# A change to a kernel

A Trainium2 kernel in Tile. Each change is traced through the code before it is run; then its result is given, and at the end why.

## The inputs

From the reference program:

~~~python
D_MODEL = 1024
BATCH = 1
SEQ = 256
DEPTH = 2
GRID_W = 64
CTX_LEN = 256
N_MIXERS = 2
D_FF = 4 * D_MODEL
CONV_WIDTH = 31
CONV_DIM = D_MODEL
MLSTM_INNER = 2 * D_MODEL
MLSTM_HEADS = 4
MLSTM_HEAD_DIM = MLSTM_INNER // MLSTM_HEADS
QKV_CONV_WIDTH = 5
CHUNK = 128
N_A = (DEPTH + 1) // 2
N_B = DEPTH // 2
ALPHA = (2 * DEPTH) ** 0.25
BETA = (8 * DEPTH) ** -0.25
LN_EPS = 1e-5
kernel_name = 'hybrid_conformer_mlstm_dit_block'
_drawn_inputs = setup_inputs
def setup_inputs(seed: int = 0) -> dict:
    key = jax.random.key(seed)
    ks = iter(jax.random.split(key, 48))
    def nrm(shape, scale):
        return jax.random.normal(next(ks), shape, jnp.float32) * scale
    D, E, H = D_MODEL, MLSTM_INNER, MLSTM_HEADS
    i_bias = nrm((N_B, 2, H), 0.1)
    f_bias = jnp.linspace(3.0, 6.0, H)[None, None, :] + nrm((N_B, 2, H), 0.1)
    b_gate = jnp.concatenate([i_bias[:, 0], f_bias[:, 0], i_bias[:, 1], f_bias[:, 1]], axis=-1)
    return {
        'x': nrm((BATCH, SEQ, D), 1.0),
        'c': nrm((BATCH, D), 1.0),
        'ctx': nrm((BATCH, CTX_LEN, D), 1.0),
        'c_ctx': nrm((D,), 1.0),
        'ada_w': nrm((DEPTH, D, 6 * D), 0.5 * D ** -0.5),
        'ada_b': nrm((DEPTH, 6 * D), 0.02),
        'ln1_g': 1.0 + nrm((DEPTH, D), 0.05),
        'ln1_b': nrm((DEPTH, D), 0.02),
        'ln2_g': 1.0 + nrm((DEPTH, D), 0.05),
        'ln2_b': nrm((DEPTH, D), 0.02),
        'mlp_w1': nrm((DEPTH, D, D_FF), D ** -0.5),
        'mlp_w2': nrm((DEPTH, D_FF, D), BETA * D_FF ** -0.5),
        'conv_w_pw1': nrm((N_A, D, 2 * CONV_DIM), D ** -0.5),
        'conv_b_pw1': nrm((N_A, 2 * CONV_DIM), 0.02),
        'conv_w_dw': nrm((N_A, CONV_WIDTH, CONV_DIM), CONV_WIDTH ** -0.5),
        'conv_b_dw': nrm((N_A, CONV_DIM), 0.02),
        'conv_ln_g': 1.0 + nrm((N_A, CONV_DIM), 0.05),
        'conv_ln_b': nrm((N_A, CONV_DIM), 0.02),
        'conv_w_pw2': nrm((N_A, CONV_DIM, D), BETA * CONV_DIM ** -0.5),
        'conv_b_pw2': nrm((N_A, D), 0.02),
        'ml_w_up': nrm((N_B, D, 2 * E), D ** -0.5),
        'ml_w_conv': nrm((N_B, QKV_CONV_WIDTH, E), QKV_CONV_WIDTH ** -0.5),
        'ml_b_conv': nrm((N_B, E), 0.02),
        'ml_w_q': nrm((N_B, E, E), E ** -0.5),
        'ml_w_k': nrm((N_B, E, E), E ** -0.5),
        'ml_w_v': nrm((N_B, E, E), E ** -0.5),
        'ml_w_gate': nrm((N_B, 3 * E, 4 * H), (3 * E) ** -0.5),
        'ml_b_gate': b_gate,
        'ml_w_o': nrm((N_B, E, 2 * E), E ** -0.5),
        'ml_b_o': nrm((N_B, 2 * E), 0.02),
        'ml_gn_g': 1.0 + nrm((N_B, E), 0.05),
        'ml_skip': 1.0 + nrm((N_B, E), 0.05),
        'ml_w_down': nrm((N_B, E, D), BETA * E ** -0.5),
    }
def setup_inputs(seed=0):
    import zlib
    import numpy as np
    out = dict(_drawn_inputs(seed))
    spreads = {}
    factors = {'ada_b': 3.146,
     'conv_b_pw1': 8.0,
     'conv_b_dw': 8.0,
     'conv_ln_g': 8.0,
     'conv_ln_b': 22.548,
     'conv_b_pw2': 8.0,
     'ml_b_conv': 8.0,
     'ml_b_o': 25.839,
     'ml_gn_g': 28.757,
     'ml_skip': 27.235}
    for name, (base, spread) in spreads.items():
        noise = np.random.default_rng([zlib.crc32(name.encode()), seed]).standard_normal(out[name].shape)
        drawn = base * np.exp(spread * noise) if base else spread * noise
        out[name] = __import__('jax').numpy.asarray(drawn.astype(out[name].dtype))
    for name, factor in factors.items():
        out[name] = (out[name] * factor).astype(out[name].dtype)
    return out
~~~

## The kernel

This version passes the check below. Parts that the changes do not touch are left out, as marked.

~~~python
from contextlib import ExitStack
import concourse.bass as bass
import concourse.tile as tile
from concourse import mybir
from concourse.masks import make_identity, make_lower_triangular, make_upper_triangular
from concourse._compat import with_exitstack
F32 = mybir.dt.float32
F32R = mybir.dt.float32r
BF16 = mybir.dt.bfloat16
I32 = mybir.dt.int32
AF = mybir.ActivationFunctionType
ALU = mybir.AluOpType
P = 128
D = 1024
DT = D // P
E = 2048
ET = E // P
FF = 4096
T = 512
C = 256
H = 4
DH = E // H
NTAP = 31
L = 128
QTAP = 5
ALPHA = 4.0 ** 0.25
EPS = 1e-5
NEG = -1e30
NW = 4
class Z:
    fd = [3, 6, 7]
    wq0 = 2
    pin0 = True
    nsilu = 2
    nz = 1
    pre4 = 1
    kw2 = 2
    preX = 1
# ... lines 39 to 45 stand in the diff
    ("ln1_g1", DT), ("ln1_b1", DT), ("ln2_g1", DT), ("ln2_b1", DT),
    ("b_pw1", 16), ("cln_g", DT), ("cln_b", DT), ("b_pw2", DT),
    ("b_conv", ET), ("w_conv", ET * QTAP), ("gn_g", ET), ("skip", ET),
    ("b_gate", 64),
]
_OFF = {}
_n = 0
for _name, _w in _VECS:
    _OFF[_name] = (_n, _w)
    _n += _w
NV = _n
SIN = [0.04908738521150206, -1.9713259752628328e-05, 2.375024666952367e-09, -1.362541721690793e-13,
# ... lines 58 to 64 stand in the diff
    con = ctx.enter_context(tc.tile_pool(name="con", bufs=1))
    wp = ctx.enter_context(tc.tile_pool(name="wp", bufs=1))
    tp = ctx.enter_context(tc.tile_pool(name="tp", bufs=1))
    xp = ctx.enter_context(tc.tile_pool(name="xp", bufs=1))
    pp = ctx.enter_context(tc.tile_pool(name="pp", bufs=1, space=PSUM))
    dp = ctx.enter_context(tc.tile_pool(name="dp", bufs=1, space=bass.MemoryType.DRAM))
    uid = [0]
    def nm(s):
        uid[0] += 1
        return f"{s}_{uid[0]}"
    def tmp(tag, dt=F32):
        return tp.tile([P, T], dt, tag=tag, name=nm(tag), bufs={"E": 4, "S": 2, "L": 2, "F": 1}[tag])
    def maker(pool, tag, bufs):
        def make(dt=F32):
            return pool.tile([P, T], dt, tag=tag, name=nm(tag), bufs=bufs)
        return make
    X = maker(xp, "x", DT)
    def psum(tag="mm"):
        return pp.tile([P, 512], F32, tag=tag, name=nm(tag), bufs={"mm": 3, "ln": 2, "fl": 1, "cv": 2}[tag])
    phase = []
    def open_pool(name):
        cm = tc.tile_pool(name=name, bufs=1)
        phase.append(cm)
        return cm.__enter__()
    def close_pool():
        phase.pop().__exit__(None, None, None)
    vecs = con.tile([P, NV], F32, name="vecs")
    nc.sync.dma_start(vecs, vecs_d)
    def V(name, i=0, n=1):
        o = _OFF[name][0]
        return vecs[:, o + i:o + i + n]
# ... lines 96 to 98 left out
    ident = con.tile([P, P], F32, name="ident")
    make_identity(nc, ident)
    ones = con.tile([P, P], F32, name="ones")
    nc.vector.memset(ones, 1.0)
    inv_h = con.tile([P, P], F32, name="inv_h")
    nc.vector.memset(inv_h, 1.0 / DH)
    inv_c = con.tile([P, 1], F32, name="inv_c")
    nc.vector.memset(inv_c, 1.0 / D)
    eps = con.tile([P, 1], F32, name="eps")
    nc.vector.memset(eps, EPS)
    fold = con.tile([P, 16], F32, name="fold")
    nc.vector.tensor_tensor(fold, ident[:, 0:16], ident[:, 32:48], op=ALU.add)
    for j in (2, 3):
        nc.vector.tensor_tensor(fold, fold, ident[:, 32 * j:32 * j + 16], op=ALU.add)
    foldg = con.tile([P, 16], F32, name="foldg")
    nc.vector.tensor_tensor(foldg, ident[:, 0:16], ident[:, 16:32], op=ALU.add)
    for j in range(2, 8):
        nc.vector.tensor_tensor(foldg, foldg, ident[:, 16 * j:16 * j + 16], op=ALU.add)
    def raw_load(src):
        raw = wp.tile([P, 2048], F32, tag="raw", name=nm("raw"), bufs=3)
        nc.sync.dma_start(raw[:, :src.shape[-1]], src)
        return raw
    def split(hi, lo, src):
        c = nc.scalar.copy(hi, src)
        nc.vector.tensor_tensor(lo, src, hi.bitcast(F32), op=ALU.subtract)
        return c.ins
    anchors = []
    def split_w(src, make=None):
        n = src.shape[-1]
        if make is not None:
            his, los = [], []
            for i in range(0, n, T):
                his.append(make(F32R))
                los.append(make(F32R))
                split(his[-1], los[-1], src[:, i:i + T])
            return his, los
        hi = wp.tile([P, 1024], F32R, tag="wh", name=nm("wh"), bufs=NW)[:, :n]
        lo = wp.tile([P, 1024], F32R, tag="wl", name=nm("wl"), bufs=NW)[:, :n]
        anchors.append(split(hi, lo, src))
        return hi, lo
    pin = [False]
    def mm3(ps, wh, wl, xh, xl, start, stop):
        a = nc.tensor.matmul(ps, wh, xh, start=start, stop=False)
        if pin[0]:
            tc.keep_in_program_order(a)
        nc.tensor.matmul(ps, wh, xl, start=False, stop=False)
        nc.tensor.matmul(ps, wl, xh, start=False, stop=stop)
    def mm3t(ps, xh, xl, wh, wl, start, stop):
        nc.tensor.matmul(ps, xh, wh, start=start, stop=False)
        nc.tensor.matmul(ps, xl, wh, start=False, stop=False)
        nc.tensor.matmul(ps, xh, wl, start=False, stop=stop)
    def kcol(w, kt):
        if isinstance(w[0], list):
            w, kt = (w[0][kt // 4], w[1][kt // 4]), kt % 4
        return w[0][:, kt * P:(kt + 1) * P], w[1][:, kt * P:(kt + 1) * P]
    def gemm(*a, **k):
        for _ in gemm_steps(*a, **k):
            pass
    def gemm_steps(w_ap, groups, rhs, n, epi, ko=0, pre=None):
# ... lines 158 to 163 left out
        pre = pre or {}
        raws = {}
        if ko:
            ws, pss = [], []
# ... lines 168 to 180 left out
        for gi, g in enumerate(groups):
# ... lines 182 to 184 left out
            pss = {m: psum()[:, :n] for m in ms}
            for kh in range(kh_n):
                raw = raws.get(g)
                for m in ms:
                    w = pre.get((g, kh, m))
                    if w is None:
                        if raw is None:
                            raw = raw_load(w_ap[g, kh])
# ... lines 193 to 201 left out
        for _ in gemm2_steps(*a, **k):
            pass
    def gemm2_steps(w_ap, groups, rhs, order, epi, keep, ko=0, pre=None):
        ws = dict(pre or {})
        raws = {}
# ... lines 207 to 213 left out
        for i, (s, sl) in enumerate(order):
            r = [(h_[:, sl], l_[:, sl]) for h_, l_ in rhs] if not isinstance(rhs, dict) else rhs[s]
            k0 = ko if i == 0 else 0
            if k0:
                pss = [psum("mm" if m < 3 else "cv")[:, :C] for m in range(k0)]
# ... lines 219 to 240 left out
    ada = [con.tile([P, 48, 2], F32, name=f"ada{l}") for l in range(2)]
    def ada_mm(ps, blocks, v=0, first=True, last=True):
        for kt in range(DT):
# ... lines 244 to 248 left out
    def ada_fold(sb, n, nu=1, tag="fl"):
        tr = psum(tag)
# ... lines 251 to 254 left out
    def ada_load(u):
        ts = []
        for half in range(2):
            raw = raw_load(ada_w[u, half])
            ts += [raw[:, i * 512:(i + 1) * 512] for i in range(4)]
        return ts
    class Ada:
        def __init__(self, u0, nu):
            self.u0, self.nu, self.n = u0, nu, 0
        def mm(self):
# ... lines 265 to 272 left out
        def end(self):
            nu, o = self.nu, _OFF["ada_b0"][0] + 4 * self.u0
            tr = ada_fold(self.sb, 512, nu)
# ... lines 276 to 298 left out
    def ad(l, s, which):
        i = ["sh1", "sc1", "g1", "sh2", "sc2", "g2"].index(which)
        return ada[l][:, i * DT:(i + 1) * DT, s]
    def comb(l, gname, bname, sc, sh, streams=(0, 1)):
        ca = con.tile([P, 2, DT], F32, name=nm("ca"))
        cb = con.tile([P, 2, DT], F32, name=nm("cb"))
# ... lines 305 to 309 left out
    def alpha_cols(gname, bname):
        t = con.tile([P, 2, DT], F32, name=nm("al"))
        nc.vector.tensor_scalar(t[:, 0, :], VA(gname), ALPHA, None, op0=ALU.mult)
        nc.vector.tensor_scalar(t[:, 1, :], VA(bname), ALPHA, None, op0=ALU.mult)
        return t
    LO, HI = slice(0, C), slice(C, T)
    HALVES = [(0, LO), (1, HI)]
    HALVES_D = [slice(0, 512), slice(512, D)]
    class Norm:
# ... lines 319 to 321 left out
        def add(self, t, pin=False):
# ... lines 323 to 338 left out
        def feed(self, t):
            if len(self.ts) == 4:
                self.mean()
            self.add(t)
            if len(self.ts) > 4:
                for x_ in self.ts[self.i:]:
                    self.shift(x_)
# ... lines 346 to 363 left out
        def finish(self):
            n, nb = self.n, self.n // P
            mu = self.col(self.acc, 1.0 / D)
            ms = self.col(self.s2, 1.0 / D)
            nc.vector.tensor_tensor(mu, mu, self.kc, op=ALU.subtract)
            m2 = con.tile([P, nb], F32, name=nm("lc"))
            nc.vector.tensor_tensor(m2, mu, mu, op=ALU.mult)
            nc.vector.tensor_tensor(ms, ms, m2, op=ALU.subtract)
            nc.scalar.activation(ms, ms, AF.Sqrt, bias=eps)
            rn = con.tile([P, 2 * nb], F32, name=nm("lc"))
            nc.vector.reciprocal(rn[:, :nb], ms)
            nc.vector.scalar_tensor_tensor(rn[:, nb:], mu, -1.0, rn[:, :nb], op0=ALU.mult, op1=ALU.mult)
            outp = []
            for i in range(0, 2 * nb, 4):
                dg = tmp("L")
                nc.vector.tensor_tensor(
                    dg.rearrange("p (b c) -> p b c", b=4),
                    ident.rearrange("p (o c) -> p o c", o=1).broadcast_to([P, 4, P]),
                    rn[:, i:i + 4].rearrange("p (b o) -> p b o", o=1).broadcast_to([P, 4, P]), op=ALU.mult)
                ps = psum("ln")
                nc.tensor.matmul(ps, ones, dg, start=True, stop=True)
                outp += [ps[:, j:j + n] for j in range(0, T, n)]
            self.rstd, self.nmr = outp
        def apply(self, f, sl=slice(None)):
            t = self.ts[f][:, sl]
            nc.vector.tensor_tensor(t, t, self.rstd[:, sl], op=ALU.mult)
            nc.vector.tensor_tensor(t, t, self.nmr[:, sl], op=ALU.add)
            return t
# ... lines 392 to 395 left out
        for _ in range(4):
# ... lines 397 to 401 left out
    def affine_half(hi, lo, src, s, ca, cb, f):
        t = tmp("S")[:, :C]
        for o_ in (hi, t):
            nc.scalar.activation(o_, src, AF.Identity, scale=ca[:, s, f:f + 1], bias=cb[:, s, f:f + 1])
        nc.vector.tensor_tensor(lo, t, hi.bitcast(F32), op=ALU.subtract)
    def affine_split(hi, lo, src, ca, cb, f):
        t = tmp("S")
        for s, sl in HALVES:
# ... lines 410 to 412 left out
        nc.vector.tensor_tensor(lo, t, hi.bitcast(F32), op=ALU.subtract)
    qa = open_pool("qa")
    U = maker(qa, "u", 3 * DT)
# ... lines 416 to 422 left out
    o0 = _OFF["ada_b0"][0]
    st = {}
    def start0(f):
        t = X()
        raw = raw_load(ada0_w[f])
# ... lines 428 to 431 left out
        ps = psum("fl")[:, :2 * P]
# ... lines 433 to 435 left out
        st[f] = wr, sb
    def start1(f):
        tr = ada_fold(st[f][1], 2 * P, tag="ln")
# ... lines 439 to 443 left out
        st[f] = split_w(st[f][0][:, 0:KO0 * P])
# ... lines 445 to 447 left out
    pin[0] = Z.pin0
# ... lines 449 to 455 left out
    pin[0] = False
# ... lines 457 to 483 left out
    for t_ in (tab[:, 0:3 * L], tab[:, 3 * L:5 * L]):
# ... lines 485 to 487 left out
        nc.vector.tensor_tensor(t_, t_, tz, op=ALU.add)
        nc.vector.scalar_tensor_tensor(tz, t_, -1.0, t_, op0=ALU.mult, op1=ALU.max)
        nc.vector.tensor_scalar(t_, tz, -1.0, L / 4, op0=ALU.mult, op1=ALU.add)
        nc.vector.tensor_tensor(sq_, t_, t_, op=ALU.mult)
# ... lines 492 to 494 left out
        nc.vector.scalar_tensor_tensor(t_, tz, SIN[0], t_, op0=ALU.add, op1=ALU.mult)
# ... lines 496 to 508 left out
    for h_ in range(2):
# ... lines 510 to 515 left out
    def gate_w(part, t):
        t3 = t.rearrange("p (k c) -> p k c", c=32)
        raw = raw_load(wg_d[part])
# ... lines 519 to 521 left out
    wgp = [gate_w(0, qa.tile([P, T], F32, name="wgq0")),
           con.tile([P, T], F32, name="wgq").rearrange("p (k c) -> p k c", c=32)]
    nc.gpsimd.memset(wgp[1], 0.0)
    wqs = []
    def wgq_step():
        kt = len(wqs)
# ... lines 528 to 531 left out
        raw = raw_load(wqT[kt])
# ... lines 533 to 544 left out
    A = padp.tile([P, 4, D], F32, name="A")
# ... lines 546 to 548 left out
    def pw1_epi(m, ps):
# ... lines 550 to 557 left out
        tr = psum("ln")
# ... lines 559 to 565 left out
        sl = slice(h * 512, (h + 1) * 512)
# ... lines 567 to 589 left out
        for i, g_ in enumerate((G1, G2)):
# ... lines 591 to 604 left out
    def token_norm(tt):
        mv = con.tile([P, 4], F32, name=nm("mv"))
# ... lines 607 to 613 left out
    def pre_pw2(g):
        raw = raw_load(pw2[g, 0])
# ... lines 616 to 634 left out
    cb = adp.tile([P, 2, D], F32, name="cb")
    hp = open_pool("hidp")
    HD = maker(hp, "hid", 2 * DT)
    lnp = norm_pair(maker(hp, "ln", 3))
    sact = {0: [], 1: []}
    def silu(s):
        for f in range(DT):
            if f % 2 == 0:
                tr = psum("ln")
            xn = tr[:, f % 2 * C:f % 2 * C + C]
# ... lines 645 to 655 left out
    for _ in silu(0):
# ... lines 657 to 659 left out
        nc.vector.tensor_tensor(gb[:, s, :], ad(0, s, "g1"), VA("b_pw2"), op=ALU.mult)
    for s, sl in HALVES:
# ... lines 662 to 665 left out
    def ln1_half(s, sl):
        lnp[s].finish()
        if not cab:
            cab.extend(comb(0, "ln1_g0", "ln1_b0", "sc2", "sh2"))
        for f in range(DT):
            xn = lnp[s].apply(f)
            if s == 0:
                uu.append((U(F32R), U(F32R)))
            affine_half(uu[f][0][:, sl], uu[f][1][:, sl], xn, s, *cab, f)
    def pw2_epi(m, ps, s, sl):
        nc.vector.scalar_tensor_tensor(x[m][:, sl], ps, ad(0, s, "g1")[:, m:m + 1], x[m][:, sl],
                                       op0=ALU.mult, op1=ALU.add)
        lnp[s].feed(x[m][:, sl])
        if m == 2 * 4 - 1:
            ln1_half(s, sl)
    side = silu(1)
    for _ in gemm2_steps(pw2, range(4), sact, HALVES, pw2_epi, HD, ko=4, pre=pre2):
        for _ in range(Z.nsilu):
            next(side, None)
    def mlp(w1, w2, uu, res, n, g2, feed, hmake, after, each1=None, each=None, keep=None, pre=None):
        def part(c):
            hid = {}
            def e1(m, ps, s=None, sl=slice(0, n)):
                r, q = tmp("E")[:, :ps.shape[-1]], tmp("E")[:, :ps.shape[-1]]
                nc.scalar.activation(r, ps, AF.Relu)
                nc.vector.tensor_tensor(q, r, r, op=ALU.mult)
                if m not in hid:
                    if n == T:
                        hid[m] = hmake(F32R), hmake(F32R)
                    else:
                        t = hmake(F32R)
                        hid[m] = t[:, :n], t[:, n:2 * n]
                split(hid[m][0][:, sl], hid[m][1][:, sl], q)
                if each1:
                    each1(c, m, s)
            groups = range(4 * c, 4 * c + 4)
            if keep and c == 0:
                gemm2(w1, groups[:3], uu, HALVES, e1, keep, ko=3)
                gemm(w1, groups[3:], uu, n, lambda m, ps: e1(m + 6, ps))
            else:
                gemm(w1, groups, uu, n, e1, ko=0 if c else 3 + Z.pre4 if pre else 3, pre=pre if c == 0 else None)
            after(c)
            def e2(m, ps, s=None, sl=slice(0, n)):
                for s_, g, sl_ in g2:
                    if s is None or s == s_:
                        p_ = ps if s is not None else ps[:, sl_]
                        nc.vector.scalar_tensor_tensor(res[m][:, sl_], p_, g[:, m:m + 1], res[m][:, sl_],
                                                       op0=ALU.mult, op1=ALU.add)
                if c == 3:
                    feed(m, s)
                if each:
                    each(c, m, s)
            hs = [hid[i] for i in range(8)]
            if keep and c == 3:
                gemm2(w2[c], range(4), hs, HALVES[::-1], e2, keep)
            else:
                gemm(w2[c], range(4), hs, n, e2, ko=Z.kw2)
        for c in range(4):
            part(c)
    al = alpha_cols("ln1_g0", "ln1_b0")
    def after0(c):
        if c == 0:
            for f in range(DT):
                nc.vector.tensor_scalar(x[f], x[f], al[:, 0, f:f + 1], al[:, 1, f:f + 1], op0=ALU.mult, op1=ALU.add)
    ada_g2, ada_n = Ada(10, 2), AdaRows(0, 48)
    nc.sync.dma_start(cb, cc_d.rearrange("(o s) c -> o s c", o=1).broadcast_to([P, 2, D]))
    for s_ in range(2):
        for h_ in HALVES_D:
            sg_ = tmp("E")
            nc.scalar.activation(sg_, cb[:, s_, h_], AF.Sigmoid)
            nc.vector.tensor_tensor(cb[:, s_, h_], cb[:, s_, h_], sg_, op=ALU.mult)
    def each1(c, m, s):
        if c == 0 and s != 0:
            if m in (3, 5):
                ada_g2.mm()
            elif m == 7:
                ada_g2.end()
        if c:
            ada_n.step()
    def each0(c, m, s):
# ... lines 746 to 752 stand in the diff
        if m == 7:
            lns[s].finish()
            if not cab1:
                ada_n.flush()
                cab1.extend(comb(1, "ln2_g0", "ln2_b0", "sc1", "sh1"))
            if s == 1:
                for _ in u1_half(s):
                    pass
    def u1_half(s):
        for f in range(DT):
            xn = lns[s].apply(f)
            t = U(F32R)
            affine_half(t[:, LO], t[:, HI], xn, s, *cab1, f)
            u1[s].append((t[:, LO], t[:, HI]))
            yield
    mlp(w1_0, w2_0, uu, x, T, [(s, ad(0, s, "g2"), sl) for s, sl in HALVES], feed0, HD, after0, each1, each0, keep=U)
    al = alpha_cols("ln2_g0", "ln2_b0")
    close_pool()
    close_pool()
    qc = open_pool("qc")
    XM = maker(qc, "xm", 16)
    def B(name):
        return qc.tile([P, 2, C + 4], F32, tag="pad", name=nm(name), bufs=4)
    v_dr = [dp.tile([P, 4, DH], F32, name=f"v_dr{h}") for h in range(H)]
    zs_dr = [dp.tile([P, 8, C], F32, name=f"zs_dr{h}") for h in range(H)]
    xc_dr = [dp.tile([P, 4, T], F32, name=f"xc_dr{m}") for m in range(4)]
    xl_dr = [dp.tile([P, 8, C], F32, name=f"xl_dr{m}") for m in range(2)]
    def z_epi(m, ps):
        sg = tmp("E")
# ... lines 782 to 799 stand in the diff
    def x_epi(m, ps):
        pad = B("pad5")
        nc.gpsimd.memset(pad[:, :, 0:2], 0.0)
        nc.gpsimd.memset(pad[:, :, C + 2:C + 4], 0.0)
        mid = pad[:, :, 2:C + 2]
        nc.scalar.copy(mid, s2_(ps))
        nc.scalar.dma_start(xl_dr[m // 8][:, m % 8, :], pad[:, 1, 2:C + 2])
        hi, lo = XM(F32R), (X if m % 2 else U)(F32R)
        nc.scalar.copy(hi, ps)
        nc.vector.tensor_tensor(s2_(lo), mid, s2_(hi.bitcast(F32)), op=ALU.subtract)
        xm.append((hi, lo))
        acc, sg = tmp("E"), tmp("E")
        nc.scalar.activation(s2_(acc), pad[:, :, 0:C], AF.Identity, scale=V("w_conv", m * QTAP), bias=V("b_conv", m))
        for k in range(1, QTAP):
            nc.vector.scalar_tensor_tensor(s2_(acc), pad[:, :, k:k + C], V("w_conv", m * QTAP + k), s2_(acc),
                                           op0=ALU.mult, op1=ALU.add)
        nc.scalar.activation(sg, acc, AF.Sigmoid)
        nc.vector.tensor_tensor(acc, acc, sg, op=ALU.mult)
        nc.scalar.dma_start(xc_dr[m // 4][:, m % 4, :], acc)
        sk = tmp("E")
        nc.scalar.mul(sk[:, :C], acc[:, HI], V("skip", m))
        nc.scalar.dma_start(zs_dr[m // 4][:, 4 + m % 4, :], sk[:, :C])
    gemm(up_x, range(8), u1, T, x_epi)
    gps = psum("cv")
    seen = set()
    def gate_acc(j, w, t, last=False):
        nc.tensor.matmul(gps[32 * j:32 * j + 32, :], w, t, start=j not in seen, stop=last,
                         tile_position=(0, 32 * j), skip_group_check=True)
        seen.add(j)
    wgv = gate_w(2, qc.tile([P, T], F32, name="wgv"))
    vts = []
    def v_epi(m, ps):
        vt = B("vt").rearrange("p a b -> p (a b)")[:, :T]
        nc.scalar.copy(vt, ps)
        vts.append(vt)
        flush()
        late.append(lambda: v_out(m, vt))
    def v_out(m, vt):
# ... lines 838 to 840 left out
        tr = psum("ln")
        for b in range(4):
            nc.tensor.transpose(tr[:, b * P:(b + 1) * P], vt[:, b * P:(b + 1) * P], ident)
        vk = tmp("E")
        nc.scalar.copy(vk, tr)
# ... lines 846 to 851 left out
    def xc_load(m0):
        rx = raw_load(xc_dr[m0 // 4].rearrange("p b c -> p (b c)"))
        make = U if m0 < 12 else XC
        for j in range(4):
            hi, lo = make(F32R), make(F32R)
            split(hi, lo, rx[:, j * T:(j + 1) * T])
            xcs.append((hi, lo))
    vstep = 0
    for _ in gemm_steps(wv, range(8), xm, T, v_epi):
# ... lines 861 to 868 left out
    XC, RR = maker(qd, "xc", 8), maker(qd, "rr", 4)
    rx = raw_load(wq[0, 0])
    preq = {(0, 0, m): split_w(rx[:, m * 1024:(m + 1) * 1024]) for m in (0, 1)}
# ... lines 872 to 874 left out
    nc.sync.dma_start(rk, wg_d[1].rearrange("p (k c) -> p k c", c=16))
    S = {}
    xcl = [(h_[:, HI], l_[:, HI]) for h_, l_ in xcs]
# ... lines 878 to 889 left out
    def pair(p):
# ... lines 891 to 906 left out
        for m in range(ET):
            if m % 2 == 0:
                raw = raw_load(wk[p, m // 2])
                ws = [split_w(raw[:, i * 1024:(i + 1) * 1024]) for i in range(2)]
# ... lines 911 to 917 left out
            if p == 1 and m % 4 == 2:
                rx = raw_load(xc_dr[m // 4].rearrange("p b c -> p (b c)"))
# ... lines 920 to 938 left out
    def decay(_):
# ... lines 940 to 957 left out
        nc.scalar.activation(ex, fa, AF.Exp, scale=-1.0)
# ... lines 959 to 1003 left out
    rx = raw_load(wo[0, 0, 0])
# ... lines 1005 to 1010 left out
    qe = open_pool("qe")
# ... lines 1012 to 1016 left out
    XL, OG, PW = maker(qe, "xl", ET), maker(qe, "og", 13), maker(qe, "pw", 14)
    BO, ES = [lambda n_=n_, w_=w_, b_=b_: qe.tile([P, 2, w_], F32, tag=n_, name=nm(n_), bufs=b_) for n_, w_, b_ in (("bo", DH, 1), ("es", C, 2))]
    BLK = [slice(0, P), slice(P, C)]
    pw = {}
    def weights(h):
        es = ES()
        short = PW(F32R)
        for d in range(2):
# ... lines 1025 to 1028 left out
            for i, b in enumerate(blocks[d]):
# ... lines 1030 to 1042 left out
                if q1 - q0 == C:
                    t = PW(F32R)
                    hi, lo = t[:, LO], t[:, HI]
                else:
                    hi, lo = short[:, 2 * d * P:(2 * d + 1) * P], short[:, (2 * d + 1) * P:(2 * d + 2) * P]
# ... lines 1048 to 1056 left out
        for d in range(2):
            for t in range(2):
                nc.tensor.matmul(den[:, 2 * d + t:2 * d + t + 1], es[:, d, BLK[t]], ones[:, 0:1], start=True, stop=True)
        rden[h] = rd = con.tile([P, 2, 2], F32, name=nm("rden"))
# ... lines 1061 to 1065 left out
        nc.vector.reciprocal(rd, rd)
    xls = []
    for i in range(2):
        rx = raw_load(xl_dr[i].rearrange("p b c -> p (b c)"))
        for j in range(8):
            t = XL(F32R)
            split(t[:, LO], t[:, HI], rx[:, j * C:(j + 1) * C])
            xls.append((t[:, LO], t[:, HI]))
    og, yy, rden = {}, {}, {}
    def gate_o(h):
        bo = BO()
        nc.sync.dma_start(bo, bo_d[h:h + 1].broadcast_to([P, 2 * DH]).rearrange("p (d c) -> p d c", d=2))
        for d in range(2):
            pss = [psum() for _ in range(2)]
            for q in range(4):
                ws = preo if (h, d, q) == (0, 0, 0) else None
                if ws is None:
                    raw = raw_load(wo[h, d, q])
                for i in range(2):
                    w = ws[i] if ws else split_w(raw[:, i * 1024:(i + 1) * 1024])
                    for t in range(2):
                        for k in range(2):
                            kt = 4 * q + 2 * i + k
                            sl = slice(k * 512, (k + 1) * 512)
                            mm3t(pss[t], xls[kt][0][:, BLK[t]], xls[kt][1][:, BLK[t]], w[0][:, sl], w[1][:, sl],
                                 kt == 0, kt == ET - 1)
                        if q == 3 and i == 1:
                            og[h, d, t] = o_ = OG()
                            nc.vector.tensor_tensor(o_, pss[t], bo[:, d, :], op=ALU.add)
                            nc.scalar.activation(o_, o_, AF.Sigmoid)
                    yield
    def attend(h):
        rv = raw_load(v_dr[h].rearrange("p b c -> p (b c)"))
        vs = [split_w(rv[:, i * 1024:(i + 1) * 1024]) for i in range(2)]
        yield
        st_, mv = con.tile([P, 2, 6], F32, name=nm("gst")), con.tile([P, 2, 4], F32, name=nm("gmv"))
        hs = []
        for t in range(2):
            for d in range(2):
                ps = psum("cv")
                bl = [b for b in blocks[d] if rng[d, b][0] <= t * P < rng[d, b][1]]
                for i, b in enumerate(bl):
                    hi, lo = pw[h, d, b]
                    sl = slice(t * P - rng[d, b][0], t * P - rng[d, b][0] + P)
                    vh, vl = [v_[:, (b % 2) * DH:(b % 2 + 1) * DH] for v_ in vs[b // 2]]
                    mm3t(ps, hi[:, sl], lo[:, sl], vh, vl, i == 0, i == len(bl) - 1)
                o_ = og[h, d, t]
                nc.vector.scalar_tensor_tensor(o_, ps, rden[h][:, d, t:t + 1], o_, op0=ALU.mult, op1=ALU.mult)
                yield
            hj = og[h, 0, t]
            nc.vector.tensor_tensor(hj, hj, og[h, 1, t], op=ALU.add)
            nc.vector.bn_stats(st_[:, t, :], hj)
            nc.vector.bn_aggr(mv[:, t, 0:2], st_[:, t, :])
            hs.append(hj)
            yield
        rz = raw_load(zs_dr[h].rearrange("p b c -> p (b c)"))
        nc.scalar.activation(mv[:, :, 2:3], mv[:, :, 1:2], AF.Sqrt, bias=eps)
        nc.vector.reciprocal(mv[:, :, 2:3], mv[:, :, 2:3])
        nc.vector.scalar_tensor_tensor(mv[:, :, 3:4], mv[:, :, 0:1], -1.0, mv[:, :, 2:3], op0=ALU.mult, op1=ALU.mult)
        yield
        for t in range(2):
            nc.scalar.activation(hs[t], hs[t], AF.Identity, scale=mv[:, t, 2:3], bias=mv[:, t, 3:4])
        yield
        yy[h] = []
        for jp in range(2):
            tr = psum("ln")
            for jj in range(2):
                j = 2 * jp + jj
                for t in range(2):
                    nc.tensor.transpose(tr[:, jj * C + t * P:jj * C + (t + 1) * P], hs[t][:, j * P:(j + 1) * P], ident)
            y = og[h, 1, jp]
            for jj in range(2):
                j, sl = 2 * jp + jj, slice(jj * C, (jj + 1) * C)
# ... lines 1139 to 1175 stand in the diff
            acc_ += per
            while acc_ >= 1:
                acc_ -= 1
# ... lines 1179 to 1215 stand in the diff
    return w.reshape(k // 1024, 8, P, o // 256, 2, P).transpose(3, 0, 2, 4, 1, 5).reshape(o // 256, k // 1024, P, 2048)
def _cols(v):
    return v.reshape(-1, P).T
def _layout(np, i):
    g = {k: np.asarray(v) for k, v in i.items()}
    a = {}
    a["xT"] = np.concatenate([g["ctx"][0], g["x"][0]], axis=0).T
    vec = {
        "c_ctx": _cols(g["c_ctx"]), "c": _cols(g["c"][0]),
        "b_pw1": _cols(g["conv_b_pw1"][0]),
        "cln_g": _cols(g["conv_ln_g"][0]), "cln_b": _cols(g["conv_ln_b"][0]),
        "b_pw2": _cols(g["conv_b_pw2"][0]), "b_conv": _cols(g["ml_b_conv"][0]),
        "w_conv": g["ml_w_conv"][0].T.reshape(ET, P, QTAP).transpose(1, 0, 2).reshape(P, ET * QTAP),
        "gn_g": _cols(g["ml_gn_g"][0]), "skip": _cols(g["ml_skip"][0]),
        "b_gate": np.tile(g["ml_b_gate"][0], (P, 4)),
    }
    for l in range(2):
        vec[f"ada_b{l}"] = _cols(g["ada_b"][l])
        for n in ("ln1_g", "ln1_b", "ln2_g", "ln2_b"):
            vec[f"{n}{l}"] = _cols(g[n][l])
    a["vecs_d"] = np.concatenate([vec[n] for n, _ in _VECS], axis=1)
    a["wdw_d"] = np.concatenate([g["conv_w_dw"][0], g["conv_b_dw"][0][None]], axis=0)
    aw = g["ada_w"].reshape(2, DT, P, 6 * D)
    a["ada_w"] = aw[0].reshape(2, 4, P, 12, 512).transpose(3, 0, 2, 1, 4).reshape(12, 2, P, 2048)
    a["ada1_w"] = g["ada_w"][1].T.reshape(24, 2, P, D).transpose(0, 2, 1, 3).reshape(24, P, 2 * D)
    a["cc_d"] = np.stack([g["c_ctx"], g["c"][0]])
    a["ada0_w"] = aw[0, :, :, :2 * D].reshape(DT, P, 2, DT, P).transpose(3, 1, 0, 2, 4).reshape(DT, P, 2048)
    a["wg_d"] = g["ml_w_gate"][0].reshape(3, ET, P, 16).transpose(0, 2, 1, 3).reshape(3, P, 256)
    pw1 = g["conv_w_pw1"][0].reshape(D, 2, DT, P).transpose(0, 2, 1, 3)[:, :, ::-1, :].reshape(D, 2 * D)
    a["pw1a"] = pw1[:, :512].reshape(DT, P, 512)
    a["pw1"] = _blocks(pw1[:, 512:])
# ... lines 1247 to 1253 stand in the diff
    a["wo"] = g["ml_w_o"][0].reshape(4, 4, P, 2, H, DH).transpose(4, 3, 0, 2, 1, 5).reshape(H, 2, 4, P, 2048)
    a["bo_d"] = g["ml_b_o"][0].reshape(2, H, DH).transpose(1, 0, 2).reshape(H, 2 * DH)
# ... lines 1256 to 1264 stand in the diff
    import concourse.bacc as _bacc
    import concourse.tile as _tile
    from concourse import mybir as _mybir
    from concourse.bass_utils import run_bass_kernel_spmd as _run
    nc = _bacc.Bacc("TRN2", target_bir_lowering=False, num_devices=1)
    arrays, args = _layout(_np, inputs), []
# ... lines 1271 to 1278 stand in the diff
~~~

## The check

Each version is built for the chip and then run in the instruction-level simulator with its race detector on. The run must end, and the outputs must be finite and agree with the reference within bounds. A version can fail by a data race, a semaphore race, a deadlock, NaN or inf, wrong values, a read of memory that it has not written, or a refusal by the build. The simulator fills memory that was never written with NaN and refuses most reads of bytes that still belong to an earlier tile. Tile gives a tile its slot at its first write; tiles of one tag take their slots in the order in which the code first writes them, while other ready work may be reordered; a deadlock over slots is found when the kernel is built.

## Change 1, to the kernel above

~~~diff
--- before.py
+++ after.py
@@ -39,7 +39,7 @@
     pipeS = 1
     apsum = 'mm'
     dpsum = 'mm'
-    att = [['o0', 'G0 W0 W1', 2], ['o1', 'A0 W2', 1.6], ['o2', 'A1 W3 D0', 2.1], ['o3', 'A2', 1], ['D1 D2', 'A3', 1.2], ['D3', '', 0]]
+    att = [['o0', 'G0 W0 W1', 2], ['o1', 'A0 W2', 1.6], ['o2', 'A1 W3', 1.6], ['o3', 'A2', 1], ['D0 D1 D2', 'A3', 1.2]]
 _VECS = [
     ("c_ctx", DT), ("c", DT), ("ada_b0", 48), ("ada_b1", 48),
     ("ln1_g0", DT), ("ln1_b0", DT), ("ln2_g0", DT), ("ln2_b0", DT),
@@ -58,7 +58,7 @@
        4.5547093986116045e-18, -9.525127885874304e-23]
 MAGIC = 1.5 * 2.0 ** 23
 @with_exitstack
-def hybrid_kernel(ctx: ExitStack, tc: tile.TileContext, xT, vecs_d, cc_d, wdw_d, ada0_w, ada_w, ada1_w, wg_d, pw1a, pw1, pw2, w1_0, w2_0,
+def hybrid_kernel(ctx: ExitStack, tc: tile.TileContext, xT, vecs_d, cc_d, rows_d, wdw_d, ada0_w, ada_w, ada1_w, wg_d, pw1a, pw1, pw2, w1_0, w2_0,
                   w1_1, w2_1, up_x, up_z, wv, wo, bo_d, wk, wq, wqT, wdown, out):
     nc = tc.nc
     PSUM = bass.MemoryType.PSUM
@@ -746,7 +746,7 @@
         if c < 3:
             ada_n.step()
     lns = norm_pair(maker(hp, "ln", 3))
-    cab1, u1, hl = [], {0: [], 1: []}, []
+    cab1, u1 = [], {0: [], 1: []}
     def feed0(m, s):
         sl = HALVES[s][1]
         lns[s].feed(x[m][:, sl])
@@ -782,18 +782,33 @@
         nc.scalar.activation(sg[:, :C], ps, AF.Sigmoid)
         nc.vector.tensor_tensor(sg[:, C:], ps, sg[:, :C], op=ALU.mult)
         nc.scalar.dma_start(zs_dr[m // 4][:, m % 4, :], sg[:, C:])
+    g_dr = [dp.tile([D], F32, name=f"g_dr{i}") for i in range(2)]
+    for i, o in enumerate((2 * DT, 5 * DT)):
+        nc.scalar.dma_start(g_dr[i].rearrange("(f p) -> p f", p=P), ada[1][:, o:o + DT, 1])
+    hl = [[xp.tile([P, T], F32, name=f"hl{t}{h_}") for h_ in range(2)] for t in range(2)]
+    def rows():
+        for h_ in range(2):
+            fm = []
+            for f in range(4 * h_, 4 * h_ + 4):
+                if f % 2 == 0:
+                    fm.append(tmp("E"))
+                nc.vector.tensor_scalar(fm[-1][:, f % 2 * C:f % 2 * C + C], x[f][:, HI], al[:, 0, f:f + 1],
+                                        al[:, 1, f:f + 1], op0=ALU.mult, op1=ALU.add)
+            yield
+            for t in range(2):
+                tr = psum("ln")
+                for j in range(4):
+                    nc.tensor.transpose(tr[:, j * P:(j + 1) * P], fm[j // 2][:, j % 2 * C + t * P:j % 2 * C + (t + 1) * P],
+                                        ident)
+                nc.scalar.copy(hl[t][h_], tr)
+            yield
     side = u1_half(0)
+    side2 = rows()
     for i, _ in enumerate(gemm_steps(up_z, range(8), u1[1], C, z_epi, ko=3)):
-        if i % Z.nz == 0:
-            next(side, None)
-    for _ in side:
-        pass
-    for f in range(0, DT, 2):
-        t = xp.tile([P, T], F32, name=f"hl{f}")
-        for i in range(2):
-            nc.vector.tensor_scalar(t[:, i * C:(i + 1) * C], x[f + i][:, HI], al[:, 0, f + i:f + i + 1],
-                                    al[:, 1, f + i:f + i + 1], op0=ALU.mult, op1=ALU.add)
-            hl.append(t[:, i * C:(i + 1) * C])
+        next(side if i < DT else side2, None)
+    for s_ in (side, side2):
+        for _ in s_:
+            pass
     xm = []
     def s2_(t):
         return t.rearrange("p (s t) -> p s t", s=2)
@@ -1139,37 +1154,58 @@
                 nc.vector.scalar_tensor_tensor(y[:, sl], tr[:, sl], V("gn_g", 4 * h + j), rz[:, (4 + j) * C:(5 + j) * C],
                                                op0=ALU.mult, op1=ALU.add)
             nc.vector.tensor_tensor(y, y, rz[:, 2 * jp * C:2 * (jp + 1) * C], op=ALU.mult)
-            hi, lo = OG(F32R), OG(F32R)
+            make = OG if h % 2 else X
+            hi, lo = make(F32R), make(F32R)
             split(hi, lo, y)
             yy[h] += [(hi[:, sl], lo[:, sl]) for sl in (LO, HI)]
             yield
-    g1 = ad(1, 1, "g1")
-    t_ = [X(), X()]
-    ln = Norm(C, [t_[0][:, LO], t_[0][:, HI], t_[1][:, LO]])
-    def down(h, tag):
+    st1, mv1 = con.tile([P, 2, 2, 6], F32, name="st1"), con.tile([P, 2, 3], F32, name="mv1")
+    dacc = {}
+    def down(h):
+        if h == 0:
+            for t in range(2):
+                for h_ in range(2):
+                    dacc[t, h_] = psum("fl" if t and h_ else "mm")
+            for h_ in range(2):
+                g1r.append(PW())
+                nc.sync.dma_start(g1r[h_], row(g_dr[0][h_ * T:(h_ + 1) * T]))
+        last = h == H - 1
+        ws = []
         for q in range(2):
             raw = raw_load(wdown[h, q])
-            for i in range(4):
-                if i % 2 == 0:
-                    w = split_w(raw[:, i * 512:i * 512 + 1024])
-                m = 4 * q + i
-                ps = psum(tag)[:, :C]
-                pin[0] = h == H - 1 and m == 7
-                for kt in range(4):
-                    mm3(ps, *kcol(w, (i % 2) * 4 + kt), *yy[h][kt], kt == 0, kt == 3)
-                pin[0] = False
-                nc.vector.scalar_tensor_tensor(hl[m], ps, g1[:, m:m + 1], hl[m], op0=ALU.mult, op1=ALU.add)
-                if h == H - 1:
-                    ln.feed(hl[m])
-                yield
+            for i in range(2):
+                w = split_w(raw[:, i * D:(i + 1) * D], XL if last else None)
+                ws.append(w if last else tuple([v_[:, h_ * T:(h_ + 1) * T] for h_ in range(2)] for v_ in w))
+                if not last:
+                    kt = 2 * q + i
+                    for t in range(2):
+                        for h_ in range(2):
+                            down_mm(h, kt, t, h_, ws[kt])
+                    yield
+        if last:
+            for t in range(2):
+                for h_ in range(2):
+                    for kt in range(4):
+                        down_mm(h, kt, t, h_, ws[kt])
+                    tm, r = tmp("E"), hl[t][h_]
+                    nc.vector.tensor_tensor(tm, dacc[t, h_], g1r[h_], op=ALU.mult)
+                    nc.vector.tensor_tensor(r, r, tm, op=ALU.add)
+                    nc.vector.bn_stats(st1[:, t, h_, :], r)
+                    yield
+    def down_mm(h, kt, t, h_, w):
+        yh, yl = yy[h][kt]
+        mm3t(dacc[t, h_], yh[:, BLK[t]], yl[:, BLK[t]], w[0][h_], w[1][h_], h == 0 and kt == 0, h == H - 1 and kt == 3)
+    def row(src):
+        return src.rearrange("(o c) -> o c", o=1).broadcast_to([P, src.shape[0]])
+    def root(mv, st):
+        nc.vector.bn_aggr(mv[:, 0:2], st.rearrange("p h c -> p (h c)"))
+        nc.scalar.activation(mv[:, 2:3], mv[:, 1:2], AF.Sqrt, bias=eps)
+        nc.vector.reciprocal(mv[:, 2:3], mv[:, 2:3])
+    g1r = []
     def chain(names):
         for n_ in names.split():
-            if n_[0] == "D":
-                yield from down(int(n_[1]), "mm" if main_is_down else "fl")
-            else:
-                yield from dict(G=decay, W=weights, o=gate_o, A=attend)[n_[0]](int(n_[1]))
+            yield from dict(G=decay, W=weights, o=gate_o, A=attend, D=down)[n_[0]](int(n_[1]))
     for main, side, per in Z.att:
-        main_is_down = main[0] == "D"
         side = chain(side)
         acc_ = 0.0
         for _ in chain(main):
@@ -1179,37 +1215,118 @@
                 next(side, None)
         for _ in side:
             pass
-    pre1 = {}
+    pre1 = []
     for g_ in range(2):
         rx = raw_load(w1_1[g_, 0])
-        for m in range(2 * g_, min(2 * g_ + 2, 3 + Z.pre4)):
-            pre1[m] = split_w(rx[:, (m % 2) * 1024:(m % 2 + 1) * 1024])
-    ln.finish()
+        for m in range(2):
+            pre1.append(split_w(rx[:, m * 1024:(m + 1) * 1024]))
+    trs = []
+    last = down(H - 1)
+    for t in range(2):
+        for h_ in range(2):
+            next(last)
+        root(mv1[:, t], st1[:, t])
+        if t == 0:
+            trs = [psum(n_) for n_ in ("ln", "ln", "cv", "cv")]
+        for h_ in range(2):
+            nc.vector.tensor_scalar(hl[t][h_], hl[t][h_], mv1[:, t, 0:1], mv1[:, t, 2:3], op0=ALU.subtract, op1=ALU.mult)
+            for j in range(4):
+                f = 4 * h_ + j
+                nc.tensor.transpose(trs[f // 2][:, f % 2 * C + t * P:f % 2 * C + (t + 1) * P],
+                                    hl[t][h_][:, j * P:(j + 1) * P], ident)
+    for _ in last:
+        pass
     close_pool()
     ca, cb = comb(1, "ln1_g1", "ln1_b1", "sc2", "sh2", (1,))
-    al = alpha_cols("ln1_g1", "ln1_b1")
     qf = open_pool("qf")
-    U, HD = maker(qf, "u", DT), maker(qf, "hid", 2 * DT)
+    U, HD = maker(qf, "u", DT), maker(qf, "hid", 8)
     u2 = []
     for f in range(DT):
-        xn = ln.apply(f)
-        t, y = U(F32R), tmp("S")[:, :C]
-        nc.scalar.activation(t[:, LO], xn, AF.Identity, scale=ca[:, 1, f:f + 1], bias=cb[:, 1, f:f + 1])
-        nc.vector.tensor_scalar(y, xn, ca[:, 1, f:f + 1], cb[:, 1, f:f + 1], op0=ALU.mult, op1=ALU.add)
-        nc.vector.tensor_tensor(t[:, HI], y, t.bitcast(F32)[:, LO], op=ALU.subtract)
-        u2.append((t[:, LO], t[:, HI]))
-    def after1(c):
-        if c == 0:
-            for f in range(DT):
-                nc.vector.tensor_scalar(hl[f], hl[f], al[:, 0, f:f + 1], al[:, 1, f:f + 1], op0=ALU.mult, op1=ALU.add)
-    ln = Norm(C, [t[:, :C] for t in [qf.tile([P, T], F32, name=f"ln{i}") for i in range(3)]])
-    mlp(w1_1, w2_1, u2, hl, C, [(1, ad(1, 1, "g2"), slice(0, C))], lambda m, s: ln.feed(hl[m]), HD, after1, pre=pre1)
-    ln.finish()
-    for f in range(DT):
-        xn = ln.apply(f)
-        t = tmp("E")[:, :C]
-        nc.scalar.activation(t, xn, AF.Identity, scale=V("ln2_g1", f), bias=V("ln2_b1", f))
-        nc.sync.dma_start(out[f * P:(f + 1) * P, :], t)
+        t = U(F32R)
+        affine_half(t[:, LO], t[:, HI], trs[f // 2][:, f % 2 * C:f % 2 * C + C], 1, ca, cb, f)
+        u2.append(t)
+    rws = [qf.tile([P, D], F32, name=f"row{i}") for i in range(5)]
+    for r, src in zip(rws, [rows_d[i] for i in range(4)] + [g_dr[1]]):
+        nc.sync.dma_start(r, row(src))
+    ln1g, ln1b, ln2g, ln2b, g2r = rws
+    hid = {}
+    def up_mm(ps, w, kt):
+        wh, wl = kcol(w, kt)
+        a = lambda stop: nc.tensor.matmul(ps, wh, u2[kt], start=kt == 0, stop=stop)
+        b = lambda: nc.tensor.matmul(ps[:, LO], wl, u2[kt][:, LO], start=False, stop=False)
+        if kt < DT - 1:
+            a(False)
+            b()
+        else:
+            b()
+            a(True)
+    def up_out(m, ps):
+        q = tmp("E")
+        nc.scalar.copy(q[:, HI], ps[:, HI])
+        nc.vector.tensor_tensor(q[:, LO], ps[:, LO], q[:, HI], op=ALU.add)
+        nc.vector.scalar_tensor_tensor(q[:, HI], q[:, LO], 0.0, q[:, LO], op0=ALU.max, op1=ALU.mult)
+        hid[m] = t = HD(F32R)
+        split(t[:, LO], t[:, HI], q[:, HI])
+    raws = {}
+    def weights1(m):
+        if m % 2 == 0:
+            raws["u"] = raw_load(w1_1[m // 2, 0])
+        return split_w(raws["u"][:, m % 2 * D:(m % 2 + 1) * D])
+    def weights2(j):
+        if j % 2 == 0:
+            raws["d"] = raw_load(w2_1[j // 2])
+        return split_w(raws["d"][:, j % 2 * D:(j % 2 + 1) * D])
+    def up(m):
+        w, ps = weights1(m), psum()
+        for kt in range(DT):
+            up_mm(ps, w, kt)
+        up_out(m, ps)
+    NF = FF // P
+    facc = {}
+    def fin_mm(j, t, h_, w):
+        sl = slice(h_ * T, (h_ + 1) * T)
+        mm3t(facc[t, h_], hid[j][:, t * P:(t + 1) * P], hid[j][:, C + t * P:C + (t + 1) * P], w[0][:, sl], w[1][:, sl],
+             j == 0, j == NF - 1)
+    def dn(j):
+        w = weights2(j)
+        for t in range(2):
+            for h_ in range(2):
+                fin_mm(j, t, h_, w)
+    pss = [psum("fl" if m == 3 else "mm") for m in range(4)]
+    for kt in range(DT):
+        for m in range(4):
+            up_mm(pss[m], pre1[m], kt)
+    for m in range(4):
+        up_out(m, pss[m])
+    for t in range(2):
+        for h_ in range(2):
+            facc[t, h_] = psum("cv" if t else "ln")
+    for m in range(4, NF, 2):
+        up(m)
+        up(m + 1)
+        dn(m - 4)
+        dn(m - 3)
+        if m == 6:
+            for t in range(2):
+                for h_ in range(2):
+                    r, sl = hl[t][h_], slice(h_ * T, (h_ + 1) * T)
+                    nc.vector.scalar_tensor_tensor(r, r, ALPHA, ln1g[:, sl], op0=ALU.mult, op1=ALU.mult)
+                    nc.vector.scalar_tensor_tensor(r, ln1b[:, sl], ALPHA, r, op0=ALU.mult, op1=ALU.add)
+    ws = [weights2(j) for j in range(NF - 4, NF)]
+    for t in range(2):
+        for h_ in range(2):
+            for j in range(NF - 4, NF):
+                fin_mm(j, t, h_, ws[j - NF + 4])
+            tm, r, sl = tmp("E"), hl[t][h_], slice(h_ * T, (h_ + 1) * T)
+            nc.vector.tensor_tensor(tm, facc[t, h_], g2r[:, sl], op=ALU.mult)
+            nc.vector.tensor_tensor(r, r, tm, op=ALU.add)
+            nc.vector.bn_stats(st1[:, t, h_, :], r)
+        root(mv1[:, t], st1[:, t])
+        for h_ in range(2):
+            r, sl, o_ = hl[t][h_], slice(h_ * T, (h_ + 1) * T), tmp("E")
+            nc.vector.scalar_tensor_tensor(r, r, mv1[:, t, 0:1], ln2g[:, sl], op0=ALU.subtract, op1=ALU.mult)
+            nc.vector.scalar_tensor_tensor(o_, r, mv1[:, t, 2:3], ln2b[:, sl], op0=ALU.mult, op1=ALU.add)
+            nc.sync.dma_start(out[t * P:(t + 1) * P, sl], o_)
     close_pool()
 def _blocks(w):
     k, o = w.shape
@@ -1247,7 +1364,9 @@
     a["pw2"] = _blocks(g["conv_w_pw2"][0])
     for l in range(2):
         a[f"w1_{l}"] = _blocks(g["mlp_w1"][l])
-        a[f"w2_{l}"] = np.stack([_blocks(g["mlp_w2"][l][c * D:(c + 1) * D]) for c in range(4)])
+    a["w2_0"] = np.stack([_blocks(g["mlp_w2"][0][c * D:(c + 1) * D]) for c in range(4)])
+    a["w2_1"] = g["mlp_w2"][1].reshape(16, 2, P, D).transpose(0, 2, 1, 3).reshape(16, P, 2 * D)
+    a["rows_d"] = np.stack([g[n][1] for n in ("ln1_g", "ln1_b", "ln2_g", "ln2_b")])
     a["up_x"] = _blocks(g["ml_w_up"][0][:, :E])
     a["up_z"] = _blocks(g["ml_w_up"][0][:, E:])
     a["wv"] = _blocks(g["ml_w_v"][0])
@@ -1256,9 +1375,9 @@
     a["wk"] = (g["ml_w_k"][0].T.reshape(2, 2, 4, P, 8, 2, P).transpose(0, 4, 3, 1, 5, 2, 6).reshape(2, 8, P, 2048))
     a["wq"] = _blocks(g["ml_w_q"][0])
     a["wqT"] = g["ml_w_q"][0].T.reshape(ET, P, E)
-    a["wdown"] = (g["ml_w_down"][0].reshape(H, 4, P, 2, 4, P).transpose(0, 3, 2, 4, 1, 5).reshape(H, 2, P, 2048))
+    a["wdown"] = g["ml_w_down"][0].reshape(H, 2, 2, P, D).transpose(0, 1, 3, 2, 4).reshape(H, 2, P, 2 * D)
     return {k: np.ascontiguousarray(v) for k, v in a.items()}
-_NAMES = ["xT", "vecs_d", "cc_d", "wdw_d", "ada0_w", "ada_w", "ada1_w", "wg_d", "pw1a", "pw1", "pw2", "w1_0", "w2_0", "w1_1", "w2_1", "up_x",
+_NAMES = ["xT", "vecs_d", "cc_d", "rows_d", "wdw_d", "ada0_w", "ada_w", "ada1_w", "wg_d", "pw1a", "pw1", "pw2", "w1_0", "w2_0", "w1_1", "w2_1", "up_x",
           "up_z", "wv", "wo", "bo_d", "wk", "wq", "wqT", "wdown"]
 def kernel(**inputs):
     import numpy as _np
@@ -1271,8 +1390,8 @@
     for name in _NAMES:
         arr = arrays[name]
         args.append(nc.dram_tensor(name, arr.shape, _mybir.dt.from_np(arr.dtype), kind="ExternalInput").ap())
-    o = nc.dram_tensor("out_0", (D, C), _mybir.dt.float32, kind="ExternalOutput").ap()
+    o = nc.dram_tensor("out_0", (C, D), _mybir.dt.float32, kind="ExternalOutput").ap()
     with _tile.TileContext(nc) as tc:
         hybrid_kernel(tc, *args, o)
     r = _run(nc, [{n: arrays[n] for n in _NAMES}], core_ids=[0])
-    return _np.ascontiguousarray(r.results[0]["out_0"].T).reshape(1, C, D)
+    return _np.ascontiguousarray(r.results[0]["out_0"]).reshape(1, C, D)
~~~

### Trace

1. The hunks in order.
- `att`: D0 leaves the o2 phase; the last phase becomes main `D0 D1 D2` with side `A3`; D3 leaves the table.
- Signature, `_NAMES`, `_layout`: `rows_d` added, `w2_1` and `wdown` relaid, output now (C, D).
- `g_dr` (two DRAM rows), `hl` as four token-major tiles, `rows()` using tags E and ln.
- `attend`: even heads put `yy` in tag x instead of og.
- `down`: four accumulators `dacc` in mm, mm, mm, fl, kept open over four heads; `g1r` in tag pw; last head's weights in tag xl.
- Tail: bn_stats norm, transposes into `trs` (ln, ln, cv, cv), new MLP with `up_mm`, `fin_mm`, `facc`, pool qf resized.

2. `rows_d` sits fourth in both the signature and `_NAMES`, so arguments line up. `w2_0` keeps its stack of four. `w2_1` is (16, P, 2048): entry j//2 and half j%2 hold rows 128j..128j+127, matching `weights2`. `wdown[h, q]` half i holds rows 512h+256q+128i+p, so kt = 2q+i; `yy[h]` appends jp's two halves, giving j = 0..3 in the same feature order. Closed.

3. `g_dr`: is ada[1] complete when it is copied out? `feed0` calls `ada_n.flush()` at m == 7, before the first `comb(1, ...)`, hence before this DMA. Columns 2*DT and 5*DT are g1 and g2, index 1 is stream x. The destination "p f" places element f*128+p, the feature order. Sources and destinations are single elements; the Trainium skill's DMA page calls that one descriptor per element: slow, 1024 of them, legal. The 1-D DRAM tile is unusual, but nothing printed restricts it.

4. `rows()` and ln: `u1_half(0)` still reads `lns[0]`'s rstd from a ln bank. Can `tr` take that bank and block? `next(side if i < DT else side2, None)` gives side the first eight steps, exactly its eight yields; a shorter gemm drains side before side2. So all `apply` calls precede the first `tr`. `lns[1]` was consumed inside `feed0`. Both banks can be released.

5. `rows()` indices: h_=0 takes f=0..3 into fm[0], fm[1]; for t=1, j=3 the source is fm[1][:, 384:512] and the target tr[:, 384:512]. hl[1][0] then holds tokens 128..255 by features 0..511. Tag E has 4 slots; two fm plus z_epi's single sg fit. x[f] is read here before `x_epi` takes tag x, and the alpha columns are ln2_g0's, not rebound later.

6. Tag x under `attend`: 8 slots. yy[0] takes 4 in A0, yy[2] takes 4 in A2, and D0 runs only after A2, so all 8 are live. Who else holds x? The printed holders are x itself (read out in `rows`) and `x_epi`'s odd lo tiles, operands of wv's gemm and earlier than qe; the old `t_` pair is removed. Any holder in left-out lines cannot be seen.

7. Tag og, 13 slots. o2 with A1: og[1] 4, og[2] 4, yy[1] 4 = 12. o3 with A2: og[2] 4, og[3] 4, yy[1] 4 = 12. Last phase: og[3] 4, yy[1] 4, yy[3] 4 = 12. It fits.

8. Tag pw, 14: by the last phase only head 3's weights remain, since A0..A2 have read theirs. W0 and W1 were live together under the same 14, so one head plus two `g1r` tiles fits. `g1r` is loaded in D0 and read only in D3, before `close_pool()`.

9. PSUM in the last phase: tags mm 3, ln 2, fl 1, cv 2 make 8 banks. `dacc` takes three mm and the fl; o3, W3 and decay are finished. A3 uses cv and ln only. No other allocation wants mm until `pss`, after `dacc` has been read. Do accumulation flags collide? Each `dacc` tile owns a bank; start is set only at h == 0, kt == 0. The Trainium skill's PSUM page says first_mm clears a whole bank's bits, and no second group enters these banks. Closed.

10. Tag wh/wl, 4: A3 holds two in `vs`, D needs one at a time, so progress holds. `pre1` then holds all four. Does D3 need a wh slot? `split_w(..., XL if last else None)` goes to xl: 4 weights by 2 hi and 2 lo = 16 tiles, against 16 slots freed once o3's matmuls have read `xls`. Raw: pre1's two and D3's two pass through three slots in order. No cycle.

11. D3 stepping: the loading loop yields nothing when last, so four `next(last)` calls reach the four yields after bn_stats. t=0: h_=0, h_=1, then `root` reads st1[:, 0] as 12 statistics from two 512-wide parts. Subtract then mult gives the normalised row. The transposes put f=7, t=1 at trs[3][:, 384:512]; all 8 features by 256 tokens are written before `affine_half` reads. ln and cv are free after A3. The multiply by `g1r` has one PSUM input; legal.

12. qf: 8 + 8 tiles of 2 KiB and five rows of 4 KiB = 52 KiB, against 16 + 32 + 6 = 54 KiB before. No growth.

13. `up_mm`: at kt=0 `a` starts over 512 columns (hi and lo streams), then wl adds to LO; at kt=7 wl goes first and `a` stops. LO + HI is the three-term product. `up_out` copies HI to SBUF, so the add has one PSUM operand; max(q,0)*q equals relu squared. Two engines on one bank are serialised by Tile.

14. Loop: the first four use mm×3 and fl; `facc` takes ln×2, cv×2 after `trs` is read. hid: four, plus two at m=4, then dn(0), dn(1); at most 6 of 8. m=30 runs dn(26), dn(27); the tail does 28..31, with four wh slots. Raw live "u" and "d" are two of three. Start at j=0, stop at j=31, one bank per accumulator.

15. Final norm: at m == 6, hl becomes ALPHA*(xhat*ln1g + ln1b), after the transposes read it. Then g2r*facc is added, statistics retaken, (r-mean)*ln2g, *rstd + ln2b, written token-major; the host returns it without transpose. Matches the old formula.

16. Nothing followed to a failure. The riskiest new access is the tag x reuse with all 8 slots live; the visible readers of x and of the xm lo tiles end earlier. Next is `trs` over former norm banks, closed by A3 being drained in `for _ in side`. The forecast is a pass, with doubt left for unseen x holders and the 1-D DRAM tile.

Verdict before the run: it passes the check (chance of passing: 82 in 100).

### Result

The version passed the check. It also gave the right result on a Trainium2 chip.

## Why change 1 passed

A near version deadlocked:

~~~text
DeadlockException: Deadlock detected!
Tile og_2029_12921 (needed by I-12923, InstTensorTensor from kernel.py::123) is waiting for a slot of tag 'og' of pool 'qe' (bufs=13); all of that tag's slots are held by og_1847_11944, og_1848_11945, og_1850_11956, og_1851_11957, og_1932_12403, og_1933_12404, og_1935_12415, og_1936_12416, og_1981_12643, og_1982_12652, og_2017_12857, og_2018_12866, og_2028_12920.
Tile mm_2051_13045 (needed by I-13061, InstMatmult from kernel.py::147) is waiting for a slot of tag 'mm' of pool 'pp' (bufs=3); all of that tag's slots are held by mm_2020_12874, mm_2021_12875, mm_2050_13044.
[cut]
~~~

From that version to this one:

~~~diff
--- before.py
+++ after.py
@@ -1155,5 +1155,6 @@
                                                op0=ALU.mult, op1=ALU.add)
             nc.vector.tensor_tensor(y, y, rz[:, 2 * jp * C:2 * (jp + 1) * C], op=ALU.mult)
-            hi, lo = OG(F32R), OG(F32R)
+            make = OG if h % 2 else X
+            hi, lo = make(F32R), make(F32R)
             split(hi, lo, y)
             yy[h] += [(hi[:, sl], lo[:, sl]) for sl in (LO, HI)]
~~~

The easiest break is the og count while A2 runs beside o3. Moving D0 to the last phase keeps `yy[0]` alive past A2, and og has 13 slots.

The near version puts every head's `hi, lo` in og. Its ids fit this reading: yy[0] (`og_1847`, `og_1848`, `og_1850`, `og_1851`) and yy[1] (`og_1932` to `og_1936`) hold eight. Likely og[2, 1] (`og_1981`, `og_1982`) and og[3, 0] (`og_2017`, `og_2018`) hold four, and `og_2028` is A2's first hi. That makes 13, and its lo `og_2029` waits.

The other half is likely o3's second `pss` (`mm_2020`, `mm_2021`), whose drain needs og slots behind that lo. D0 would free yy[0], but it holds `mm_2050` for `dacc` and waits for `mm_2051`.

`make = OG if h % 2 else X` takes heads 0 and 2 out of og. In o3 with A2, og then holds at most og[2], og[3] and yy[1], 12 of 13. Tag x gets yy[0] and yy[2], 8 of its `DT` = 8. The rule, that a tile waits until its tag has a free slot, comes from the message.

The trace in hindsight. The forecast was right. Step 7 decided it: 12 of 13 og slots in each of the three phases counted, recounted the same. Step 6 supplied the other half, eight x slots for yy[0] and yy[2]. The near version's second wait, on mm, is only touched by step 9, which places `dacc` after o3; that holds here because og no longer stalls o3's drain. Step 6's doubt about unseen x holders, and step 3's about the 1-D DRAM tile, are settled by the pass and the chip result. Step 8 leaned on left-out lines of `weights`, and step 4 on the unseen yields of `gemm_steps`, though draining both generators closes it either way.

To carry over. When a consumer such as D0 is moved to a later phase, recount each tag that its inputs hold in every phase they now outlive, and check whether the consumer itself waits on a tag, here mm, that a stalled producer holds.
